# A change to a kernel

A Trainium2 kernel in raw Bass. Each change is traced through the code before it is run; then its result is given, and at the end why.

## The inputs

From the reference program:

~~~python
D_MODEL = 2048
BATCH = 1
SEQ = 512
DEPTH = 1
CHUNK = 64
N_MIXERS = 2
HEAD_DIM = 128
N_HEADS = D_MODEL // HEAD_DIM
Q_BLOCK = 128
POOL_WINDOWS = (2, 4, 8, 16)
N_POOL_GROUPS = len(POOL_WINDOWS)
POOL_GROUP = D_MODEL // N_POOL_GROUPS
D_FF = -(-8 * D_MODEL // (3 * 256)) * 256
N_FOX_LAYERS = (DEPTH + N_MIXERS - 1) // N_MIXERS
N_POOL_LAYERS = DEPTH // N_MIXERS
RMS_EPS = 1e-6
NEG_INF = -1e30
kernel_name = "fox_pool_hybrid_encoder"
_drawn_inputs = setup_inputs
def setup_inputs(seed: int = 0) -> dict:
    key = jax.random.key(seed)
    ks = jax.random.split(key, 13)
    f32 = jnp.float32
    D = D_MODEL
    x = jax.random.normal(ks[0], (BATCH, SEQ, D), f32)
    mix_norm_g = 1.0 + 0.02 * jax.random.normal(ks[1], (DEPTH, D), f32)
    ffn_norm_g = 1.0 + 0.02 * jax.random.normal(ks[2], (DEPTH, D), f32)
    fox_w_in = jax.random.normal(ks[3], (N_FOX_LAYERS, D, 3 * D + N_HEADS), f32) * D ** -0.5
    fox_b_f = 2.0 + 0.5 * jax.random.normal(ks[4], (N_FOX_LAYERS, N_HEADS), f32)
    fox_q_norm_g = 1.0 + 0.02 * jax.random.normal(ks[5], (N_FOX_LAYERS, HEAD_DIM), f32)
    fox_k_norm_g = 1.0 + 0.02 * jax.random.normal(ks[6], (N_FOX_LAYERS, HEAD_DIM), f32)
    fox_w_out = jax.random.normal(ks[7], (N_FOX_LAYERS, D, D), f32) * D ** -0.5
    pool_w = jax.random.normal(ks[8], (N_POOL_LAYERS, N_POOL_GROUPS, POOL_GROUP, POOL_GROUP), f32) * POOL_GROUP ** -0.5
    pool_b = 0.01 * jax.random.normal(ks[9], (N_POOL_LAYERS, D), f32)
    pool_scale = 1.0 + 0.02 * jax.random.normal(ks[10], (N_POOL_LAYERS, D), f32)
    ffn_w_gate_up = jax.random.normal(ks[11], (DEPTH, D, 2 * D_FF), f32) * D ** -0.5
    ffn_w_down = jax.random.normal(ks[12], (DEPTH, D_FF, D), f32) * D_FF ** -0.5
    return {"x": x, "mix_norm_g": mix_norm_g, "ffn_norm_g": ffn_norm_g,
            "fox_w_in": fox_w_in, "fox_b_f": fox_b_f, "fox_q_norm_g": fox_q_norm_g,
            "fox_k_norm_g": fox_k_norm_g, "fox_w_out": fox_w_out,
            "pool_w": pool_w, "pool_b": pool_b, "pool_scale": pool_scale,
            "ffn_w_gate_up": ffn_w_gate_up, "ffn_w_down": ffn_w_down}
def setup_inputs(seed=0):
    import zlib
    import numpy as np
    out = dict(_drawn_inputs(seed))
    spreads = {}
    factors = {'mix_norm_g': 4.2, 'ffn_norm_g': 4.006, 'fox_q_norm_g': 7.391, 'fox_k_norm_g': 8.0}
    for name, (base, spread) in spreads.items():
        noise = np.random.default_rng([zlib.crc32(name.encode()), seed]).standard_normal(out[name].shape)
        drawn = base * np.exp(spread * noise) if base else spread * noise
        out[name] = __import__('jax').numpy.asarray(drawn.astype(out[name].dtype))
    for name, factor in factors.items():
        out[name] = (out[name] * factor).astype(out[name].dtype)
    return out
~~~

## The kernel

This version passes the check below. Parts that the changes do not touch are left out, as marked.

~~~python
from contextlib import ExitStack
import numpy as np
import concourse.bass as bass
from concourse import mybir
P = 128
F32 = mybir.dt.float32
F32R = mybir.dt.float32r
ALU = mybir.AluOpType
ACT = mybir.ActivationFunctionType
AX = mybir.AxisListType
EPS = 1e-6
NEG_INF = -1e30
BIG = 3.0e38
def encoder_layer(nc, x, mix_g, ffn_g, w_in, b_f, g_q, g_k, w_out, w_gu, w_down, y):
    S, D = x.shape
    NH = b_f.shape[1]
    HD = g_q.shape[1]
    FF = w_down.shape[0]
    NT = S // P
    KU = 4
    KG = D // (KU * P)
    NK = D // P
    CW = 512
    HW = S // 2
    ND = D // CW
    NP = FF // CW
    QKV = 3 * HD
    assert NT == 4 and KG == 4 and ND == 4 and HD == P and S == CW and NH == 16 and FF % CW == 0
    U_OUT = KG * NH
    U_FFN = U_OUT + KG * ND
    B_OUT, B_FFN = 4 * NH, 4 * NH + 4 * ND
    OFF = [0, 128, 384, 768]
    SW = 1280
    NSTEP = FF // (2 * P)
    BLOCKS = [8, 7, 7]
    FIRST = [0, 8, 15]
    R_DOWN = NP
    NR = NP + 2 * len(BLOCKS)
    ROUND_K = [8] * NP + [k for k in BLOCKS for _ in range(2)]
    BASE = [sum(2 * k for k in ROUND_K[:r]) for r in range(NR + 1)]
    UNITS = [(r, g, j) for r in range(NR) for g in range(2) for j in range(ROUND_K[r])]
    NU = len(UNITS)
    LANDED, HI_COUNT, T_COUNT = [], [], []
# ... lines 44 to 50 left out
        HI_COUNT.append(his)
    A11, A12, S4, S2, S1, S3, A22, A21 = range(8)
    dram_c = nc.dram_tensor("c_scratch", (NH, S), F32, kind="Internal").ap()
    dram_forms = nc.dram_tensor("forms_scratch", (NSTEP, P, 2, 7, HW), F32, kind="Internal").ap()
    dram_x1 = nc.dram_tensor("x1_scratch", (ND, P, NT, CW), F32, kind="Internal").ap()
    ctx = ExitStack()
    with ctx:
        def at(name, offset, shape, dt=F32):
            return nc.alloc_sbuf_tensor_at(name, shape, dt, offset=offset)
        def sem(name):
            return ctx.enter_context(nc.semaphore(name))
        AREA_A = 16512
        AREA_W = AREA_A + 8 * 14336
        AREA_S = AREA_W + 57344
        AREA_C = AREA_S + 32768
        a_form = at("a_form", AREA_A, [P, 8, 2, 7, HW], F32R)
        work_r = at("work_r", AREA_A, [P, 11 * 512], F32R)
        qT_hi, kT_hi = work_r[:, 0:512], work_r[:, 512:1024]
        qT_lo, kT_lo = work_r[:, 1024:1536], work_r[:, 1536:2048]
        v_hi = work_r[:, 2048:2560].rearrange("p (t c) -> p t c", t=NT)
# ... lines 71 to 95 left out
        fa_x = at("fa_x", AREA_W + 32768 + 16384, [P, 8, HW])
        rows = at("rows", AREA_S, [P, ND, NT, CW])
        fa_a = at("fa_a", AREA_S, [P, 8, HW])
        fa_a_lo = at("fa_a_lo", AREA_S, [P, 8, HW], F32R)
        c_one = at("c_one", AREA_S, [P, 2, CW])
        u_two = at("u_two", AREA_S + 4096, [P, 2, CW])
        fa_b = at("fa_b", AREA_S + 8192, [P, 8, HW])
        fa_b_lo = at("fa_b_lo", AREA_S + 8192, [P, 8, HW], F32R)
        c_neg = at("c_neg", AREA_S + 8192, [P, 2, CW])
        h_top = at("h_top", AREA_S + 16384, [P, 2, CW])
        h_bot = at("h_bot", AREA_S + 20480, [P, 2, CW])
        hs_hi = at("hs_hi", AREA_S + 24576, [P, 7, HW], F32R)
        place = [AREA_C]
        def small(name, shape, dt=F32):
            n = 4
            for s in shape[1:]:
                n *= s
            offset = place[0]
            place[0] += -(-n // 32) * 32
            assert place[0] <= 229344
            return at(name, offset, shape, dt)
# ... lines 117 to 137 left out
        def a_hi(k):
            return act_t[:, k // KU, 0, k % KU, :]
        def a_lo(k):
            return act_t[:, k // KU, 1, k % KU, :]
        G = [ctx.enter_context(nc.psum_tensor(f"gemm{i}", [P, CW], F32)) for i in range(4)]
        X = [ctx.enter_context(nc.psum_tensor(f"aux{i}", [P, CW], F32)) for i in range(4)]
        bank_a, bank_b, bank_c, bank_d = X[0:2], G[0:2], G[2:4], X[2:4]
# ... lines 145 to 174 left out
        x1_stored = [sem(f"x1_stored{d}") for d in range(ND)]
# ... lines 176 to 184 left out
        p6_read, p5_read, p7_read, p4_read = (sem("p6_read"), sem("p5_read"),
                                              sem("p7_read"), sem("p4_read"))
        c22_done, c12_done = sem("c22_done"), sem("c12_done")
        silu_top, silu_bot, hidden_done = sem("silu_top"), sem("silu_bot"), sem("hidden_done")
        hidden_tr, hidden_read = sem("hidden_tr"), sem("hidden_read")
        hs_hi_done, hs_lo_done = sem("hs_hi_done"), sem("hs_lo_done")
        hs_hi_stored, hs_lo_stored = sem("hs_hi_stored"), sem("hs_lo_stored")
        first_ld = [sem(f"first_forms_loaded{j}") for j in range(8)]
        second_ld = [sem(f"second_forms_loaded{j}") for j in range(8)]
        base_done = sem("base_done")
        x1_p12, x4_p1, x2_p5, x4_p7 = sem("x1_p12"), sem("x4_p1"), sem("x2_p5"), sem("x4_p7")
        c_out = sem("c_out")
        f32 = lambda ap: ap.bitcast(F32)
        x_cols = x.rearrange("(t p) (d c) -> d p t c", p=P, c=CW)
        y_cols = y.rearrange("(t p) (d c) -> d p t c", p=P, c=CW)
        rows_flat = rows[:].rearrange("p d t c -> p (d t c)")
        def landed(pair, j, in_proj):
            n = pair + j // 2 + 1
            return 48 * n if in_proj else 16 * n + 32 * (U_OUT // 2)
        def fixed(n):
            return isinstance(n, int)
        def wait_product(engine, r, second, nth):
            last = 7 if second else 5
            if nth == last:
                engine.wait_ge(unit_done, BASE[r] + ROUND_K[r] * (2 if second else 1))
            else:
                engine.wait_ge(product_done, 12 * r + (5 if second else 0) + nth + 1)
        block = ctx.enter_context(nc.Block())
        @block.sync
        def _(sp):
            def load(pair, j, dst, src):
                if not (fixed(pair) and 2 * pair + j < 2):
                    sp.wait_ge(w_lo_done, 2 * (2 * pair + j - 1))
                sp.dma_start(dst, src).then_inc(w_ld[j % 2], 16)
            w_in_v = w_in[:, 0:3 * D].rearrange("(g k p) (s c) -> g p k s c", k=KU, p=P, c=D)
            w_out_v = w_out.rearrange("(g k p) (d c) -> d g p k c", k=KU, p=P, c=CW)
            def load_in(h, kg):
                for s in range(3):
                    load(2 * h, kg, w_raw[:, kg % 2, :, s * HD:(s + 1) * HD],
                         w_in_v[kg, :, :, s, bass.ts(h, HD)])
            def load_c(h):
                if not (fixed(h) and h == 0):
                    sp.wait_ge(bias_done, h)
                sp.dma_start(c_key[:], dram_c[bass.ds(h, 1), :].broadcast_to((P, S)))\
                    .then_inc(ckey_ld, 16)
# ... lines 230 to 250 left out
            def store_x1(d):
                sp.wait_ge(bank_free, B_OUT + NT * (d + 1))
                sp.dma_start(dram_x1[d], rows[:, d]).then_inc(x1_stored[d], 16)
# ... lines 254 to 262 left out
            w_down_v = w_down.rearrange("(g r i p) (c x) -> g i p r c x", r=2, i=2, p=P, c=2)
            def load_forms(b, g, j):
                step = FIRST[b] + j
                sp.wait_ge(hs_hi_stored, 16 * (step + 1))
                sp.wait_ge(hs_lo_stored, 16 * (step + 1))
                if g == 0:
                    sp.dma_start(f32(a_form[:, j, :, 0:3]), dram_forms[step][:, :, 0:3])\
                        .then_inc(first_ld[j], 16)
                else:
                    sp.dma_start(f32(a_form[:, j, :, 3:7]), dram_forms[step][:, :, 3:7])\
                        .then_inc(second_ld[j], 16)
            for n in range(NU):
                r, g, j = UNITS[n]
                s = n % 4
# ... lines 277 to 293 left out
                            .then_inc(f_ld[s], 16)
                if n == 3:
                    store_x1(ND - 1)
                if n >= 4:
                    r0, g0, j0 = UNITS[n - 4]
                    b = (r0 - R_DOWN) // 2 + 1
                    if (r0 == R_DOWN - 1 or r0 > R_DOWN and (r0 - R_DOWN) % 2 == 1) \
                            and b < len(BLOCKS) and j0 < BLOCKS[b]:
                        load_forms(b, g0, j0)
                if n == BASE[R_DOWN] + 8:
                    sp.wait_ge(hidden_tr, 4 * NP)
                    sp.dma_start(rows[:, 2], dram_x1[2]).then_inc(x1_ld[2], 16)
                if n == BASE[R_DOWN] + 9:
                    sp.wait_ge(hs_lo_stored, 16 * (NSTEP - 1))
                    sp.dma_start(rows[:, 0], dram_x1[0]).then_inc(x1_ld[0], 16)
                if n == BASE[R_DOWN] + 18:
                    sp.wait_ge(hs_lo_stored, 16 * NSTEP)
                    sp.dma_start(rows[:, 1], dram_x1[1]).then_inc(x1_ld[1], 16)
                    sp.wait_ge(hs_hi_stored, 16 * NSTEP)
                    sp.dma_start(rows[:, 3], dram_x1[3]).then_inc(x1_ld[3], 16)
            for n in range(2):
                r = NR - 2 + n
                sp.wait_ge(x1_p12, r - R_DOWN + 1)
                sp.dma_start(y_cols[n][:, 0:2], rows[:, n, 0:2]).then_inc(y_stored, 16)
                sp.wait_ge(p5_read, 2 * r + 2)
                sp.dma_start(y_cols[2 + n][:, 2:4], rows[:, 2 + n, 2:4]).then_inc(y_stored, 16)
                sp.wait_ge(c_out, 4 * n + 2)
                sp.dma_start(y_cols[2 + n][:, 0:2], rows[:, 2 + n, 0:2]).then_inc(y_stored, 16)
                for t in range(2):
                    sp.wait_ge(c_out, 4 * n + 3 + t)
                    sp.dma_start(y_cols[n][:, 2 + t], rows[:, n, 2 + t]).then_inc(y_stored, 16)
            sp.wait_ge(y_stored, 16 * 2 * 5)
        def on_its_own(engine):
            engine.sem_inc(waited, 1)
# ... lines 328 to 410 left out
        def _(pe):
            mm = nc.tensor.matmul
            def three(out, a_hi, a_lo, b_hi, b_lo, first, last):
                mm(out, a_hi, b_hi, start=first, stop=False)
                mm(out, a_hi, b_lo, start=False, stop=False)
                return mm(out, a_lo, b_hi, start=False, stop=last)
            def wait_unit(pair, j):
                pe.wait_ge(w_lo_done, 2 * (2 * pair + j) + 2)
# ... lines 419 to 470 left out
            ATTN = {0: [("qk", 0), ("qk", 1)], 1: [("qk", 2)], 2: [("qk", 3)], 4: [("scores",)],
                    9: [("prob",)], 11: [("v",)]}
            ATTN_SECOND = {0: [("qk", 0)], 1: [("qk", 1)], 2: [("qk", 2)], 3: [("qk", 3)],
                           5: [("scores",)], 10: [("prob",)], 12: [("v",)]}
            ATTN_LAST = {0: [("qk", 0), ("qk", 1)], 1: [("qk", 2)], 2: [("qk", 3)], 3: [("scores",)],
# ... lines 476 to 520 left out
            def x_split(kg):
                return lambda k: pe.wait_ge(tr_lo, KU * kg + k + 1)
# ... lines 523 to 536 left out
            def keep_warm(n):
                for _ in range(n):
                    mm(G[1][:], causal_r[:, 0:P], causal_r[:], start=True, stop=True)
# ... lines 540 to 578 left out
            def product(n, form, weights, banks, wait_free, last):
                r, g, j = UNITS[n]
                hi, lo = f_hi[:, n % 3, weights], f_lo[:, n % 4, weights]
                for t in range(2):
                    if j == 0:
                        wait_free(r, t)
                    st_hi = a_form[:, j, 0, form, bass.ts(t, P)]
                    st_lo = a_form[:, j, 1, form, bass.ts(t, P)]
                    mm(banks[t][:], st_hi, hi, start=j == 0, stop=False)
                    mm(banks[t][:], st_hi, lo, start=False, stop=False)
                    i = mm(banks[t][:], st_lo, hi, start=False, stop=j == ROUND_K[r] - 1)
                    if last and t == 1:
                        i.then_inc(unit_done, 1)
                    elif j == ROUND_K[r] - 1:
                        i.then_inc(product_done, 1)
            def free_p1(r, t):
                if r > 0:
                    pe.wait_ge(p6_read, 2 * (r - 1) + t + 1)
            def free_p2(r, t):
                if r > 0:
                    pe.wait_ge(p7_read, 2 * (r - 1) + t + 1)
                else:
                    pe.wait_ge(bank_free, B_FFN)
            def free_p3(r, t):
                if r > 0:
                    pe.wait_ge(p4_read, 2 * (r - 1) + t + 1)
# ... lines 605 to 611 left out
            def free_p6(r, t):
                pe.wait_ge(p1_read, 2 * r + t + 1)
            def free_p7(r, t):
                pe.wait_ge(p2_read, 2 * r + t + 1)
            def free_p4(r, t):
                pe.wait_ge(p3_read, 2 * r + t + 1)
# ... lines 618 to 628 left out
            for n in range(NU):
# ... lines 630 to 632 left out
                if r == 0 and g == 0:
                    pe.wait_ge(aform_lo, j + 1)
                if r >= R_DOWN and (r - R_DOWN) % 2 == 0:
                    pe.wait_ge((second_ld if g else first_ld)[j], 16 * (b + 1))
                if g == 0:
                    product(n, A11, 0, bank_a, free_p1, False)
                    product(n, A12, 1, bank_b, free_p2, False)
# ... lines 640 to 654 left out
        def _(act):
# ... lines 656 to 674 left out
            def transposed_hi(n, kg, i):
                act.wait_ge(tr_done, n + KU * kg + i + 1)
                a.activation(a_hi(KU * kg + i), X[i][:], ACT.Copy,
                             scale=gain[:, n + KU * kg + i:n + KU * kg + i + 1]).then_inc(tr_hi, 1)
            def x_squares(d, t):
                if t == 0:
                    act.wait_ge(x_ld[d], 16)
                squares(NT * d + t, d, t)
            def x1_squares(d, t):
                act.wait_ge(bank_free, B_OUT + NT * d + t + 1)
                squares(NT * ND + NT * d + t, d, t)
            def squares(n, d, t):
                if n >= 2:
                    act.wait_ge(ssx_done, n - 1)
                a.activation(junk_act[:, n % 2], rows[:, d, t, :], ACT.Square, accum_out=ss_x[:, t, d:d + 1])\
                    .then_inc(ssx_done, 1)
            def evac(h, t):
                act.wait_ge(slot_done, 4 * (KG * h + KG - 1) + t + 1)
                a.activation(v_hi[:, t], G[t][:, 2 * HD:QKV], ACT.Copy, scale=rms_x[:, t:t + 1])
                a.activation(qk_raw[:, t, :], G[t][:, 0:2 * HD], ACT.Copy).then_inc(evac_act, 1)
            def qk_split(h):
                act.wait_ge(qk_tr, h + 1)
                a.activation(qT_hi, X[0][:], ACT.Copy, scale=gain_q[:]).then_inc(qk_hi, 1)
                a.activation(kT_hi, X[1][:], ACT.Copy, scale=gain[:, 2 * NK + 1:2 * NK + 2])\
                    .then_inc(qk_hi, 1)
# ... lines 700 to 705 left out
            def prob_split(h):
                for n, (bank, o, w) in enumerate(((X[1], 0, 512), (X[2], 512, 384), (X[3], 896, 384))):
                    act.wait_ge(pT_done, 3 * h + n + 1)
                    a.activation(pT_hi[:, o:o + w], bank[:, 0:w], ACT.Copy).then_inc(pT_hi_done, 1)
            def out_read(h):
                act.wait_ge(o_done, h + 1)
                a.activation(rows_flat[:, bass.ts(h, S)], X[0][:], ACT.Copy).then_inc(o_read, 1)
# ... lines 713 to 818 left out
            def weights_hi(n):
                r, g, j = UNITS[n]
                if n < 2:
                    act.wait_ge(slot_done, 4 * (U_OUT + 15 + n))
                elif n == 2:
                    act.wait_ge(aform_lo, 6)
                else:
                    act.wait_ge(unit_done, n - 2)
                if g == 0:
                    act.wait_ge(f_ld[n % 4], LANDED[n])
                    a.activation(f_hi[:, n % 3, 0:3], f_raw[:, n % 4, 0:3], ACT.Copy).then_inc(f_hi_done, 1)
                else:
                    act.wait_ge(t_step, 3 * T_COUNT[n] + 1)
                    a.activation(f_hi[:, n % 3, 0:2], f_raw[:, n % 4, 0:2], ACT.Copy).then_inc(f_hi_done, 1)
            def weights_hi_rest(n):
                act.wait_ge(t_step, 3 * T_COUNT[n] + 3)
                a.activation(f_hi[:, n % 3, 2:4], f_raw[:, n % 4, 2:4], ACT.Copy).then_inc(f_hi_done, 1)
            def read_p1(r):
                dst = u_two if r < R_DOWN else junk_act
                if r == 0:
                    act.wait_ge(x1_stored[0], 16)
                    act.wait_ge(aform_lo, 7)
                elif r < R_DOWN:
                    act.wait_ge(hs_lo_stored, 16 * (2 * r - 1))
                elif r > R_DOWN:
                    act.wait_ge(x4_p1, r - R_DOWN)
                for t in range(2):
                    wait_product(act, r, False, t)
                    a.activation(dst[:, t], bank_a[t][:], ACT.Copy).then_inc(p1_read, 1)
            def read_p3(r):
                if r == 0:
# ... lines 850 to 853 left out
            def gate_top(r):
                if r == 0:
                    act.wait_ge(rms2_done, 1)
                for t in range(2):
                    act.wait_ge(p2_read, 2 * r + t + 1)
                    a.activation(c_one[:, t], c_one[:, t], ACT.Silu, scale=rms_x[:, t:t + 1])\
                        .then_inc(silu_top, 1)
            def gate_bot(r):
                for t in range(2):
                    act.wait_ge(p4_read, 2 * r + t + 1)
                    a.activation(u_two[:, t], u_two[:, t], ACT.Silu, scale=rms_x[:, 2 + t:3 + t])\
                        .then_inc(silu_bot, 1)
            def hidden_forms(r, i):
                fa = (fa_a, fa_b)[i]
                for half, pair in ((0, slice(0, 8, 7)), (1, slice(1, 7, 5))):
                    act.wait_ge(hidden_tr, 4 * (r - 1) + 2 * i + half + 1)
                    a.activation(fa[:, pair], bank_d[half][:].rearrange("p (b c) -> p b c", b=2), ACT.Copy)\
                        .then_inc(hidden_read, 1)
            def hidden_hi(r, i):
                step = 2 * (r - 1) + i
                act.wait_ge(form_done, 8 + step + 1)
                if step == 0:
                    act.wait_ge(x1_stored[3], 16)
                else:
                    act.wait_ge(hs_hi_stored, 16 * step)
                    act.wait_ge(hs_lo_done, step)
                a.activation(hs_hi[:], (fa_a, fa_b)[i][:, 0:7], ACT.Copy).then_inc(hs_hi_done, 1)
            def store_hi(r, i):
                step = 2 * (r - 1) + i
                act.wait_ge(hs_hi_done, step + 1)
                act.dma_start(dram_forms[step][:, 0], f32(hs_hi[:])).then_inc(hs_hi_stored, 16)
            def store_lo(r, i):
                step = 2 * (r - 1) + i
                act.wait_ge(hs_lo_done, step + 1)
                act.dma_start(dram_forms[step][:, 1], f32((fa_a_lo, fa_b_lo)[i][:, 0:7]))\
                    .then_inc(hs_lo_stored, 16)
            x1_squares(ND - 1, 3)
            weights_hi(0)
            weights_hi(1)
            for n in range(NU):
# ... lines 894 to 896 left out
                if g == 0:
                    if j == 0 and hidden:
                        gate_bot(r - 1)
                    if j == 5 and hidden:
                        store_hi(r, 0)
                else:
                    if j == 1 and hidden:
                        store_hi(r, 1)
                if n + 2 < NU:
                    weights_hi(n + 2)
                if g == 0 and last:
# ... lines 908 to 912 left out
                if g == 0:
# ... lines 914 to 920 left out
                    if j == 3 and hidden:
                        hidden_forms(r, 0)
                    if j == 4 and hidden:
                        hidden_hi(r, 0)
                        hidden_forms(r, 1)
                    if j == 5 and hidden:
                        store_lo(r, 0)
                    if j == 6 and hidden:
                        hidden_hi(r, 1)
                else:
                    if j == 2 and r < R_DOWN:
                        gate_top(r)
                    if j == 5 and hidden:
                        store_lo(r, 1)
        @block.vector
        def _(dve):
            v = nc.vector
# ... lines 938 to 947 left out
            def scaled_lo(out, src, scale, hi):
                return v.scalar_tensor_tensor(out, src, scale, f32(hi), ALU.mult, ALU.subtract)
# ... lines 950 to 954 left out
            def row_sums(n):
                dve.wait_ge(ssx_done, NT * ND * (n + 1))
                v.tensor_reduce(ss_sum[:], ss_x[:], AX.X, ALU.add).then_inc(sum_done, 1)
# ... lines 958 to 1080 left out
            def block_sums(nth, fa):
                v.tensor_tensor(fa[:, S1], fa[:, A21], fa[:, A22], ALU.subtract).then_inc(form_step, 1)
                v.tensor_tensor(fa[:, S3], fa[:, A11], fa[:, A21], ALU.subtract).then_inc(form_step, 1)
                dve.wait_ge(form_step, 3 * nth + 1)
                v.tensor_tensor(fa[:, S2], fa[:, S1], fa[:, A11], ALU.subtract).then_inc(form_step, 1)
                dve.wait_ge(form_step, 3 * nth + 3)
                v.tensor_tensor(fa[:, S4], fa[:, A12], fa[:, S2], ALU.add).then_inc(form_done, 1)
            def form_sums(q, fa):
                dve.wait_ge(xform_read, 2 * q + 2)
                block_sums(q, fa)
            def form_lo(q, fa):
                dve.wait_ge(aform_hi, q + 1)
                v.tensor_tensor(a_form[:, q, 1], fa[:, 0:7], f32(a_form[:, q, 0]), ALU.subtract)\
                    .then_inc(aform_lo, 1)
            def x1_add(d, t):
                if t == 0:
                    dve.wait_ge(x_ld[d], 32)
                dve.wait_ge(slot_done, 4 * (U_OUT + KG * d + KG - 1) + t + 1)
                v.tensor_tensor(rows[:, d, t, :], G[t][:], rows[:, d, t, :], ALU.add).then_inc(bank_free, 1)
# ... lines 1100 to 1134 left out
            def weights_lo(n):
                g = UNITS[n][1]
                dve.wait_ge(f_hi_done, HI_COUNT[n])
                v.tensor_tensor(f_lo[:, n % 4, 0:3 + g], f_raw[:, n % 4, 0:3 + g],
                                f32(f_hi[:, n % 3, 0:3 + g]), ALU.subtract).then_inc(f_lo_done, 1)
            def sums_t1_t3(n):
                dve.wait_ge(f_ld[n % 4], LANDED[n])
                f = f_raw[:, n % 4]
                v.tensor_tensor(f[:, 0:2], f[:, 0:2], f[:, 1:4:2], ALU.add).then_inc(t_step, 1)
            def sums_t2_t4(n):
                f = f_raw[:, n % 4]
                dve.wait_ge(t_step, 3 * T_COUNT[n] + 1)
                v.tensor_tensor(f[:, 3], f[:, 0], f[:, 3], ALU.add).then_inc(t_step, 1)
                dve.wait_ge(t_step, 3 * T_COUNT[n] + 2)
                v.tensor_tensor(f[:, 2], f[:, 3], f[:, 2], ALU.add).then_inc(t_step, 1)
            def read_p2(r):
                for t in range(2):
                    dve.wait_ge(p1_read, 2 * r + t + 1)
                    wait_product(dve, r, False, 2 + t)
                    v.tensor_tensor(c_one[:, t], bank_b[t][:], u_two[:, t], ALU.add).then_inc(p2_read, 1)
            def second_pass_read(r):
                if r == 0:
                    dve.wait_ge(x1_stored[2], 16)
                else:
                    dve.wait_ge(hs_lo_stored, 16 * 2 * r)
                for t in range(2):
                    wait_product(dve, r, True, t)
                    v.tensor_tensor(u_two[:, t], bank_a[t][:], u_two[:, t], ALU.add).then_inc(p6_read, 1)
                for t in range(2):
                    dve.wait_ge(p6_read, 2 * r + t + 1)
                    wait_product(dve, r, True, 2 + t)
                    v.tensor_tensor(h_bot[:, t], bank_d[t][:], u_two[:, t], ALU.subtract).then_inc(p5_read, 1)
                for t in range(2):
                    dve.wait_ge(p5_read, 2 * r + t + 1)
                    wait_product(dve, r, True, 4 + t)
                    v.tensor_tensor(c_neg[:, t], bank_b[t][:], h_bot[:, t], ALU.subtract).then_inc(c22_done, 1)
                    v.tensor_tensor(u_two[:, t], bank_b[t][:], u_two[:, t], ALU.add).then_inc(p7_read, 1)
                for t in range(2):
                    dve.wait_ge(p7_read, 2 * r + t + 1)
                    wait_product(dve, r, True, 6 + t)
                    v.tensor_tensor(u_two[:, t], bank_c[t][:], u_two[:, t], ALU.add).then_inc(p4_read, 1)
# ... lines 1176 to 1186 left out
            def hidden_bot(r):
                for t in range(2):
                    dve.wait_ge(c22_done, 2 * r + t + 1)
                    dve.wait_ge(silu_bot, 2 * r + t + 1)
                    v.scalar_tensor_tensor(h_bot[:, t], c_neg[:, t], rms_neg[:, 2 + t:3 + t], u_two[:, t],
                                           ALU.mult, ALU.mult).then_inc(hidden_done, 1)
            def hidden_sums(r, i):
                step = 2 * (r - 1) + i
                dve.wait_ge(hidden_read, 2 * step + 2)
                block_sums(8 + step, (fa_a, fa_b)[i])
            def hidden_lo(r, i, forms, signals):
                dve.wait_ge(hs_hi_done, 2 * (r - 1) + i + 1)
                out, src = ((fa_a_lo, fa_a), (fa_b_lo, fa_b))[i]
                last = v.tensor_tensor(out[:, forms], src[:, forms], f32(hs_hi[:, forms]), ALU.subtract)
                if signals:
                    last.then_inc(hs_lo_done, 1)
            def add_p2_p3(r):
                n = (r - R_DOWN) % 2
                if r < R_DOWN + 2:
                    dve.wait_ge(x1_ld[n], 16)
                for t in range(2):
                    wait_product(dve, r, False, 2 + t)
                    v.tensor_tensor(rows[:, n, t], bank_b[t][:], rows[:, n, t], ALU.add).then_inc(p2_read, 1)
                if r < R_DOWN + 2:
                    dve.wait_ge(base_done, 2 * n + 2)
                for t in range(2):
                    wait_product(dve, r, False, 4 + t)
                    v.tensor_tensor(rows[:, 2 + n, t], bank_c[t][:], rows[:, 2 + n, t], ALU.add)\
                        .then_inc(p3_read, 1)
            def add_p1(r):
                n = (r - R_DOWN) % 2
                dve.wait_ge(p1_read, 2 * r + 2)
                dve.wait_ge(p2_read, 2 * r + 2)
                x1, x4 = rows[:, n, 0:2], rows[:, 2 + n, 2:4]
                v.tensor_tensor(x1, x1, junk_act[:], ALU.add).then_inc(x1_p12, 1)
                v.tensor_tensor(x4, junk_act[:], x4, ALU.subtract).then_inc(x4_p1, 1)
            def down_read(r):
                n = (r - R_DOWN) % 2
                dve.wait_ge(x4_p1, r - R_DOWN + 1)
                for t in range(2):
                    wait_product(dve, r, True, t)
                    x4 = rows[:, 2 + n, 2 + t]
                    v.tensor_tensor(x4, bank_a[t][:], x4, ALU.add).then_inc(p6_read, 1)
                for t in range(2):
                    wait_product(dve, r, True, 2 + t)
                    x2 = rows[:, n, 2 + t]
                    v.tensor_tensor(x2, bank_d[t][:], x2, ALU.add).then_inc(x2_p5, 1)
                for t in range(2):
                    dve.wait_ge(p6_read, 2 * r + t + 1)
                    wait_product(dve, r, True, 4 + t)
                    x4, x3 = rows[:, 2 + n, 2 + t], rows[:, 2 + n, t]
                    v.tensor_tensor(x4, bank_b[t][:], x4, ALU.add).then_inc(x4_p7, 1)
                    v.tensor_tensor(x3, bank_b[t][:], x3, ALU.add).then_inc(p7_read, 1)
            def add_p4(r):
                n = (r - R_DOWN) % 2
                for t in range(2):
                    dve.wait_ge(x2_p5, 2 * (r - R_DOWN) + t + (1 if r < NR - 1 else 3))
                    wait_product(dve, r, True, 6 + t)
                    x2 = rows[:, n, 2 + t]
                    i = v.tensor_tensor(x2, bank_c[t][:], x2, ALU.add)
                    if r < NR - 1:
                        i.then_inc(p4_read, 1)
                    else:
                        i.then_inc(c_out, 1)
            def finish_x4(r):
                n = (r - R_DOWN) % 2
                for t in range(2):
                    dve.wait_ge(x4_p7, 2 * (r - R_DOWN) + t + 1)
                    x4 = rows[:, 2 + n, 2 + t]
                    v.tensor_tensor(x4, bank_d[t][:], x4, ALU.subtract).then_inc(p5_read, 1)
            def last_sums(r):
                n = (r - R_DOWN) % 2
                for t in range(2):
                    dve.wait_ge(p5_read, 2 * r + t + 1)
                    dve.wait_ge(p7_read, 2 * r + t + 1)
                    x3, x4 = rows[:, 2 + n, t], rows[:, 2 + n, 2 + t]
                    v.tensor_tensor(x3, x3, x4, ALU.add).then_inc(c_out, 1)
            def last_bottom(r):
                n = (r - R_DOWN) % 2
                for t in range(2):
                    x2, x4 = rows[:, n, 2 + t], rows[:, 2 + n, 2 + t]
                    if r < NR - 1:
                        dve.wait_ge(p4_read, 2 * r + t + 1)
                        v.tensor_tensor(x2, x2, x4, ALU.subtract).then_inc(c_out, 1)
                    else:
                        dve.wait_ge(x2_p5, 2 * (r - R_DOWN) + t + 1)
                        v.tensor_tensor(x2, x2, x4, ALU.subtract).then_inc(x2_p5, 1)
            x1_add(ND - 1, 3)
            weights_lo(0)
            for n in range(NU):
                r, g, j = UNITS[n]
                hidden = 1 <= r <= R_DOWN
                last = j == ROUND_K[r] - 1
                sums = n + 2 < NU and UNITS[n + 2][1] == 1
                if sums:
                    sums_t1_t3(n + 2)
                if n + 1 < NU:
                    weights_lo(n + 1)
                if sums:
                    sums_t2_t4(n + 2)
                if g == 0:
                    if r == 0:
# ... lines 1289 to 1296 left out
                    if hidden:
# ... lines 1298 to 1302 left out
                            hidden_bot(r - 1)
                        if j == 3:
                            hidden_sums(r, 0)
                        if j == 4:
                            hidden_lo(r, 0, slice(0, 7), True)
                        if j == 5:
                            hidden_sums(r, 1)
                    if r > R_DOWN:
                        if j == 0:
                            finish_x4(r - 1)
                        if r == NR - 1 and j == 1:
                            last_sums(r - 1)
                        if r == NR - 1 and j == 2:
# ... lines 1316 to 1319 left out
                        else:
                            add_p2_p3(r)
                else:
                    if r >= R_DOWN and j == 1:
                        add_p1(r)
                    if hidden and j == 3:
                        hidden_lo(r, 1, slice(0, 3), False)
                    if hidden and j == 4:
                        hidden_lo(r, 1, slice(3, 7), True)
                    if last and r < R_DOWN:
                        second_pass_read(r)
                    if last and r >= R_DOWN:
                        down_read(r)
                        if r < NR - 1:
                            add_p4(r)
                        else:
                            finish_x4(r)
                            last_sums(r)
                            last_bottom(r)
                            add_p4(r)
_INS = ["x", "mix_norm_g", "ffn_norm_g", "fox_w_in", "fox_b_f", "fox_q_norm_g", "fox_k_norm_g",
        "fox_w_out", "ffn_w_gate_up", "ffn_w_down"]
def kernel(**inputs):
    import concourse.bacc as _bacc
    from concourse.bass_utils import run_bass_kernel_spmd as _run
    nc = _bacc.Bacc("TRN2", target_bir_lowering=False, num_devices=1)
    arrays, aps = {}, {}
    for name in _INS:
        a = np.ascontiguousarray(inputs[name])
        if a.ndim == 3:
            a = a[0]
        arrays[f"in_{name}"] = a
        aps[name] = nc.dram_tensor(f"in_{name}", a.shape, mybir.dt.from_np(a.dtype),
                                   kind="ExternalInput").ap()
    shape = arrays["in_x"].shape
    y = nc.dram_tensor("out_y", shape, F32, kind="ExternalOutput").ap()
    encoder_layer(nc, *[aps[n] for n in _INS], y)
    r = _run(nc, [arrays], core_ids=[0])
    return r.results[0]["out_y"].reshape(inputs["x"].shape)
~~~

## The check

Each version is built for the chip and then run in the instruction-level simulator with its race detector on. The run must end, and the outputs must be finite and agree with the reference within bounds. A version can fail by a data race, a semaphore race, a deadlock, NaN or inf, wrong values, a read of memory that it has not written, or a refusal by the build. The simulator fills memory that was never written with NaN and refuses most reads of bytes that still belong to an earlier tile.

## Change 1, to the kernel above

~~~diff
--- before.py
+++ after.py
@@ -51,7 +51,7 @@
         HI_COUNT.append(his)
     A11, A12, S4, S2, S1, S3, A22, A21 = range(8)
     dram_c = nc.dram_tensor("c_scratch", (NH, S), F32, kind="Internal").ap()
-    dram_forms = nc.dram_tensor("forms_scratch", (NSTEP, P, 2, 7, HW), F32, kind="Internal").ap()
+    dram_forms = nc.dram_tensor("forms_scratch", (NSTEP, P, 7, HW), F32, kind="Internal").ap()
     dram_x1 = nc.dram_tensor("x1_scratch", (ND, P, NT, CW), F32, kind="Internal").ap()
     ctx = ExitStack()
     with ctx:
@@ -64,6 +64,7 @@
         AREA_S = AREA_W + 57344
         AREA_C = AREA_S + 32768
         a_form = at("a_form", AREA_A, [P, 8, 2, 7, HW], F32R)
+        a_raw = [at(f"a_raw{j}", AREA_A + 14336 * j + 7168, [P, 7, HW]) for j in range(8)]
         work_r = at("work_r", AREA_A, [P, 11 * 512], F32R)
         qT_hi, kT_hi = work_r[:, 0:512], work_r[:, 512:1024]
         qT_lo, kT_lo = work_r[:, 1024:1536], work_r[:, 1536:2048]
@@ -96,15 +97,12 @@
         fa_x = at("fa_x", AREA_W + 32768 + 16384, [P, 8, HW])
         rows = at("rows", AREA_S, [P, ND, NT, CW])
         fa_a = at("fa_a", AREA_S, [P, 8, HW])
-        fa_a_lo = at("fa_a_lo", AREA_S, [P, 8, HW], F32R)
         c_one = at("c_one", AREA_S, [P, 2, CW])
         u_two = at("u_two", AREA_S + 4096, [P, 2, CW])
         fa_b = at("fa_b", AREA_S + 8192, [P, 8, HW])
-        fa_b_lo = at("fa_b_lo", AREA_S + 8192, [P, 8, HW], F32R)
-        c_neg = at("c_neg", AREA_S + 8192, [P, 2, CW])
+        c_neg = at("c_neg", AREA_S + 24576, [P, 2, CW])
         h_top = at("h_top", AREA_S + 16384, [P, 2, CW])
         h_bot = at("h_bot", AREA_S + 20480, [P, 2, CW])
-        hs_hi = at("hs_hi", AREA_S + 24576, [P, 7, HW], F32R)
         place = [AREA_C]
         def small(name, shape, dt=F32):
             n = 4
@@ -187,13 +185,13 @@
         c22_done, c12_done = sem("c22_done"), sem("c12_done")
         silu_top, silu_bot, hidden_done = sem("silu_top"), sem("silu_bot"), sem("hidden_done")
         hidden_tr, hidden_read = sem("hidden_tr"), sem("hidden_read")
-        hs_hi_done, hs_lo_done = sem("hs_hi_done"), sem("hs_lo_done")
-        hs_hi_stored, hs_lo_stored = sem("hs_hi_stored"), sem("hs_lo_stored")
+        forms_stored = sem("forms_stored")
         first_ld = [sem(f"first_forms_loaded{j}") for j in range(8)]
         second_ld = [sem(f"second_forms_loaded{j}") for j in range(8)]
+        down_hi, down_lo = sem("down_hi"), sem("down_lo")
         base_done = sem("base_done")
         x1_p12, x4_p1, x2_p5, x4_p7 = sem("x1_p12"), sem("x4_p1"), sem("x2_p5"), sem("x4_p7")
-        c_out = sem("c_out")
+        c_out, x2_x4 = sem("c_out"), sem("x2_x4")
         f32 = lambda ap: ap.bitcast(F32)
         x_cols = x.rearrange("(t p) (d c) -> d p t c", p=P, c=CW)
         y_cols = y.rearrange("(t p) (d c) -> d p t c", p=P, c=CW)
@@ -209,6 +207,16 @@
                 engine.wait_ge(unit_done, BASE[r] + ROUND_K[r] * (2 if second else 1))
             else:
                 engine.wait_ge(product_done, 12 * r + (5 if second else 0) + nth + 1)
+        LOAD_AT, LOAD_NTH = {}, {}
+        for b in range(len(BLOCKS)):
+            r = R_DOWN - 1 + 2 * b
+            second = BASE[r] + ROUND_K[r]
+            for j in range(BLOCKS[b]):
+                LOAD_AT[BASE[r] + 2 * j] = (b, 0, j)
+                LOAD_AT[second + 1 - ROUND_K[r] % 2 + 2 * j] = (b, 1, j)
+        assert len(LOAD_AT) == 2 * NSTEP
+        for n in sorted(LOAD_AT):
+            LOAD_NTH[LOAD_AT[n]] = len(LOAD_NTH)
         block = ctx.enter_context(nc.Block())
         @block.sync
         def _(sp):
@@ -263,14 +271,11 @@
             w_down_v = w_down.rearrange("(g r i p) (c x) -> g i p r c x", r=2, i=2, p=P, c=2)
             def load_forms(b, g, j):
                 step = FIRST[b] + j
-                sp.wait_ge(hs_hi_stored, 16 * (step + 1))
-                sp.wait_ge(hs_lo_stored, 16 * (step + 1))
+                sp.wait_ge(forms_stored, 16 * (step + 1))
                 if g == 0:
-                    sp.dma_start(f32(a_form[:, j, :, 0:3]), dram_forms[step][:, :, 0:3])\
-                        .then_inc(first_ld[j], 16)
+                    sp.dma_start(a_raw[j][:, 0:3], dram_forms[step][:, 0:3]).then_inc(first_ld[j], 16)
                 else:
-                    sp.dma_start(f32(a_form[:, j, :, 3:7]), dram_forms[step][:, :, 3:7])\
-                        .then_inc(second_ld[j], 16)
+                    sp.dma_start(a_raw[j][:, 3:7], dram_forms[step][:, 3:7]).then_inc(second_ld[j], 16)
             for n in range(NU):
                 r, g, j = UNITS[n]
                 s = n % 4
@@ -294,22 +299,19 @@
                             .then_inc(f_ld[s], 16)
                 if n == 3:
                     store_x1(ND - 1)
-                if n >= 4:
-                    r0, g0, j0 = UNITS[n - 4]
-                    b = (r0 - R_DOWN) // 2 + 1
-                    if (r0 == R_DOWN - 1 or r0 > R_DOWN and (r0 - R_DOWN) % 2 == 1) \
-                            and b < len(BLOCKS) and j0 < BLOCKS[b]:
-                        load_forms(b, g0, j0)
+                if n - 4 in LOAD_AT:
+                    load_forms(*LOAD_AT[n - 4])
                 if n == BASE[R_DOWN] + 8:
+                    for d in range(ND):
+                        sp.wait_ge(x1_stored[d], 16)
                     sp.wait_ge(hidden_tr, 4 * NP)
                     sp.dma_start(rows[:, 2], dram_x1[2]).then_inc(x1_ld[2], 16)
                 if n == BASE[R_DOWN] + 9:
-                    sp.wait_ge(hs_lo_stored, 16 * (NSTEP - 1))
+                    sp.wait_ge(forms_stored, 16 * (NSTEP - 1))
                     sp.dma_start(rows[:, 0], dram_x1[0]).then_inc(x1_ld[0], 16)
                 if n == BASE[R_DOWN] + 18:
-                    sp.wait_ge(hs_lo_stored, 16 * NSTEP)
+                    sp.wait_ge(forms_stored, 16 * NSTEP)
                     sp.dma_start(rows[:, 1], dram_x1[1]).then_inc(x1_ld[1], 16)
-                    sp.wait_ge(hs_hi_stored, 16 * NSTEP)
                     sp.dma_start(rows[:, 3], dram_x1[3]).then_inc(x1_ld[3], 16)
             for n in range(2):
                 r = NR - 2 + n
@@ -317,10 +319,13 @@
                 sp.dma_start(y_cols[n][:, 0:2], rows[:, n, 0:2]).then_inc(y_stored, 16)
                 sp.wait_ge(p5_read, 2 * r + 2)
                 sp.dma_start(y_cols[2 + n][:, 2:4], rows[:, 2 + n, 2:4]).then_inc(y_stored, 16)
-                sp.wait_ge(c_out, 4 * n + 2)
+                sp.wait_ge(c_out, 2 * n + 2)
                 sp.dma_start(y_cols[2 + n][:, 0:2], rows[:, 2 + n, 0:2]).then_inc(y_stored, 16)
                 for t in range(2):
-                    sp.wait_ge(c_out, 4 * n + 3 + t)
+                    if n == 0:
+                        sp.wait_ge(x2_x4, t + 1)
+                    else:
+                        sp.wait_ge(c_out, 5 + t)
                     sp.dma_start(y_cols[n][:, 2 + t], rows[:, n, 2 + t]).then_inc(y_stored, 16)
             sp.wait_ge(y_stored, 16 * 2 * 5)
         def on_its_own(engine):
@@ -633,7 +638,7 @@
                 if r == 0 and g == 0:
                     pe.wait_ge(aform_lo, j + 1)
                 if r >= R_DOWN and (r - R_DOWN) % 2 == 0:
-                    pe.wait_ge((second_ld if g else first_ld)[j], 16 * (b + 1))
+                    pe.wait_ge(down_lo, LOAD_NTH[b, g, j] + 1)
                 if g == 0:
                     product(n, A11, 0, bank_a, free_p1, False)
                     product(n, A12, 1, bank_b, free_p2, False)
@@ -839,7 +844,7 @@
                     act.wait_ge(x1_stored[0], 16)
                     act.wait_ge(aform_lo, 7)
                 elif r < R_DOWN:
-                    act.wait_ge(hs_lo_stored, 16 * (2 * r - 1))
+                    act.wait_ge(forms_stored, 16 * (2 * r - 1))
                 elif r > R_DOWN:
                     act.wait_ge(x4_p1, r - R_DOWN)
                 for t in range(2):
@@ -865,28 +870,20 @@
                         .then_inc(silu_bot, 1)
             def hidden_forms(r, i):
                 fa = (fa_a, fa_b)[i]
+                if i == 1 and r > 1:
+                    act.wait_ge(forms_stored, 16 * 2 * (r - 1))
                 for half, pair in ((0, slice(0, 8, 7)), (1, slice(1, 7, 5))):
                     act.wait_ge(hidden_tr, 4 * (r - 1) + 2 * i + half + 1)
                     a.activation(fa[:, pair], bank_d[half][:].rearrange("p (b c) -> p b c", b=2), ACT.Copy)\
                         .then_inc(hidden_read, 1)
-            def hidden_hi(r, i):
+            def store_forms(r, i):
                 step = 2 * (r - 1) + i
                 act.wait_ge(form_done, 8 + step + 1)
-                if step == 0:
-                    act.wait_ge(x1_stored[3], 16)
-                else:
-                    act.wait_ge(hs_hi_stored, 16 * step)
-                    act.wait_ge(hs_lo_done, step)
-                a.activation(hs_hi[:], (fa_a, fa_b)[i][:, 0:7], ACT.Copy).then_inc(hs_hi_done, 1)
-            def store_hi(r, i):
-                step = 2 * (r - 1) + i
-                act.wait_ge(hs_hi_done, step + 1)
-                act.dma_start(dram_forms[step][:, 0], f32(hs_hi[:])).then_inc(hs_hi_stored, 16)
-            def store_lo(r, i):
-                step = 2 * (r - 1) + i
-                act.wait_ge(hs_lo_done, step + 1)
-                act.dma_start(dram_forms[step][:, 1], f32((fa_a_lo, fa_b_lo)[i][:, 0:7]))\
-                    .then_inc(hs_lo_stored, 16)
+                act.dma_start(dram_forms[step], (fa_a, fa_b)[i][:, 0:7]).then_inc(forms_stored, 16)
+            def down_forms_hi(b, g, j):
+                act.wait_ge((second_ld if g else first_ld)[j], 16 * (b + 1))
+                forms = slice(3, 7) if g else slice(0, 3)
+                a.activation(a_form[:, j, 0, forms], a_raw[j][:, forms], ACT.Copy).then_inc(down_hi, 1)
             x1_squares(ND - 1, 3)
             weights_hi(0)
             weights_hi(1)
@@ -897,11 +894,6 @@
                 if g == 0:
                     if j == 0 and hidden:
                         gate_bot(r - 1)
-                    if j == 5 and hidden:
-                        store_hi(r, 0)
-                else:
-                    if j == 1 and hidden:
-                        store_hi(r, 1)
                 if n + 2 < NU:
                     weights_hi(n + 2)
                 if g == 0 and last:
@@ -921,17 +913,16 @@
                     if j == 3 and hidden:
                         hidden_forms(r, 0)
                     if j == 4 and hidden:
-                        hidden_hi(r, 0)
                         hidden_forms(r, 1)
-                    if j == 5 and hidden:
-                        store_lo(r, 0)
+                    if j == 4 and hidden:
+                        store_forms(r, 0)
                     if j == 6 and hidden:
-                        hidden_hi(r, 1)
+                        store_forms(r, 1)
                 else:
                     if j == 2 and r < R_DOWN:
                         gate_top(r)
-                    if j == 5 and hidden:
-                        store_lo(r, 1)
+                if n - 3 in LOAD_AT:
+                    down_forms_hi(*LOAD_AT[n - 3])
         @block.vector
         def _(dve):
             v = nc.vector
@@ -1155,8 +1146,7 @@
             def second_pass_read(r):
                 if r == 0:
                     dve.wait_ge(x1_stored[2], 16)
-                else:
-                    dve.wait_ge(hs_lo_stored, 16 * 2 * r)
+                    dve.wait_ge(x1_stored[3], 16)
                 for t in range(2):
                     wait_product(dve, r, True, t)
                     v.tensor_tensor(u_two[:, t], bank_a[t][:], u_two[:, t], ALU.add).then_inc(p6_read, 1)
@@ -1194,12 +1184,11 @@
                 step = 2 * (r - 1) + i
                 dve.wait_ge(hidden_read, 2 * step + 2)
                 block_sums(8 + step, (fa_a, fa_b)[i])
-            def hidden_lo(r, i, forms, signals):
-                dve.wait_ge(hs_hi_done, 2 * (r - 1) + i + 1)
-                out, src = ((fa_a_lo, fa_a), (fa_b_lo, fa_b))[i]
-                last = v.tensor_tensor(out[:, forms], src[:, forms], f32(hs_hi[:, forms]), ALU.subtract)
-                if signals:
-                    last.then_inc(hs_lo_done, 1)
+            def down_forms_lo(b, g, j):
+                dve.wait_ge(down_hi, LOAD_NTH[b, g, j] + 1)
+                forms = slice(3, 7) if g else slice(0, 3)
+                v.tensor_tensor(a_form[:, j, 1, forms], a_raw[j][:, forms], f32(a_form[:, j, 0, forms]),
+                                ALU.subtract).then_inc(down_lo, 1)
             def add_p2_p3(r):
                 n = (r - R_DOWN) % 2
                 if r < R_DOWN + 2:
@@ -1228,10 +1217,6 @@
                     x4 = rows[:, 2 + n, 2 + t]
                     v.tensor_tensor(x4, bank_a[t][:], x4, ALU.add).then_inc(p6_read, 1)
                 for t in range(2):
-                    wait_product(dve, r, True, 2 + t)
-                    x2 = rows[:, n, 2 + t]
-                    v.tensor_tensor(x2, bank_d[t][:], x2, ALU.add).then_inc(x2_p5, 1)
-                for t in range(2):
                     dve.wait_ge(p6_read, 2 * r + t + 1)
                     wait_product(dve, r, True, 4 + t)
                     x4, x3 = rows[:, 2 + n, 2 + t], rows[:, 2 + n, t]
@@ -1240,14 +1225,24 @@
             def add_p4(r):
                 n = (r - R_DOWN) % 2
                 for t in range(2):
-                    dve.wait_ge(x2_p5, 2 * (r - R_DOWN) + t + (1 if r < NR - 1 else 3))
                     wait_product(dve, r, True, 6 + t)
                     x2 = rows[:, n, 2 + t]
-                    i = v.tensor_tensor(x2, bank_c[t][:], x2, ALU.add)
+                    v.tensor_tensor(x2, bank_c[t][:], x2, ALU.add).then_inc(p4_read, 1)
+            def add_p5(r):
+                n = (r - R_DOWN) % 2
+                for t in range(2):
                     if r < NR - 1:
-                        i.then_inc(p4_read, 1)
-                    else:
-                        i.then_inc(c_out, 1)
+                        dve.wait_ge(p4_read, 2 * r + t + 1)
+                    wait_product(dve, r, True, 2 + t)
+                    x2 = rows[:, n, 2 + t]
+                    v.tensor_tensor(x2, bank_d[t][:], x2, ALU.add).then_inc(x2_p5, 1)
+            def add_last_p4(r):
+                n = (r - R_DOWN) % 2
+                for t in range(2):
+                    dve.wait_ge(x2_x4, 2 + t + 1)
+                    wait_product(dve, r, True, 6 + t)
+                    x2 = rows[:, n, 2 + t]
+                    v.tensor_tensor(x2, bank_c[t][:], x2, ALU.add).then_inc(c_out, 1)
             def finish_x4(r):
                 n = (r - R_DOWN) % 2
                 for t in range(2):
@@ -1264,13 +1259,9 @@
             def last_bottom(r):
                 n = (r - R_DOWN) % 2
                 for t in range(2):
+                    dve.wait_ge(x2_p5, 2 * (r - R_DOWN) + t + 1)
                     x2, x4 = rows[:, n, 2 + t], rows[:, 2 + n, 2 + t]
-                    if r < NR - 1:
-                        dve.wait_ge(p4_read, 2 * r + t + 1)
-                        v.tensor_tensor(x2, x2, x4, ALU.subtract).then_inc(c_out, 1)
-                    else:
-                        dve.wait_ge(x2_p5, 2 * (r - R_DOWN) + t + 1)
-                        v.tensor_tensor(x2, x2, x4, ALU.subtract).then_inc(x2_p5, 1)
+                    v.tensor_tensor(x2, x2, x4, ALU.subtract).then_inc(x2_x4, 1)
             x1_add(ND - 1, 3)
             weights_lo(0)
             for n in range(NU):
@@ -1278,10 +1269,13 @@
                 hidden = 1 <= r <= R_DOWN
                 last = j == ROUND_K[r] - 1
                 sums = n + 2 < NU and UNITS[n + 2][1] == 1
-                if sums:
+                meeting = (g == 0 and j == ROUND_K[r] - 2) or (g == 1 and j == 0)
+                if sums and not meeting:
                     sums_t1_t3(n + 2)
                 if n + 1 < NU:
                     weights_lo(n + 1)
+                if sums and meeting:
+                    sums_t1_t3(n + 2)
                 if sums:
                     sums_t2_t4(n + 2)
                 if g == 0:
@@ -1303,12 +1297,11 @@
                             hidden_bot(r - 1)
                         if j == 3:
                             hidden_sums(r, 0)
-                        if j == 4:
-                            hidden_lo(r, 0, slice(0, 7), True)
                         if j == 5:
                             hidden_sums(r, 1)
                     if r > R_DOWN:
                         if j == 0:
+                            add_p5(r - 1)
                             finish_x4(r - 1)
                         if r == NR - 1 and j == 1:
                             last_sums(r - 1)
@@ -1320,12 +1313,8 @@
                         else:
                             add_p2_p3(r)
                 else:
-                    if r >= R_DOWN and j == 1:
+                    if r >= R_DOWN and j == 4:
                         add_p1(r)
-                    if hidden and j == 3:
-                        hidden_lo(r, 1, slice(0, 3), False)
-                    if hidden and j == 4:
-                        hidden_lo(r, 1, slice(3, 7), True)
                     if last and r < R_DOWN:
                         second_pass_read(r)
                     if last and r >= R_DOWN:
@@ -1333,10 +1322,13 @@
                         if r < NR - 1:
                             add_p4(r)
                         else:
+                            add_p5(r)
                             finish_x4(r)
                             last_sums(r)
                             last_bottom(r)
-                            add_p4(r)
+                            add_last_p4(r)
+                if n - 4 in LOAD_AT:
+                    down_forms_lo(*LOAD_AT[n - 4])
 _INS = ["x", "mix_norm_g", "ffn_norm_g", "fox_w_in", "fox_b_f", "fox_q_norm_g", "fox_k_norm_g",
         "fox_w_out", "ffn_w_gate_up", "ffn_w_down"]
 def kernel(**inputs):
~~~

### Trace

**Step 1. The diff, in order.**
- `dram_forms` loses its hi/lo axis.
- `a_raw[j]` is new, at `AREA_A + 14336*j + 7168`.
- `fa_a_lo`, `fa_b_lo` and `hs_hi` go; `c_neg` moves to `AREA_S + 24576`.
- Four `hs_*` semaphores go; `forms_stored`, `down_hi`, `down_lo`, `x2_x4` come.
- `LOAD_AT` and `LOAD_NTH` are new.
- SP: `load_forms`, the x1 reloads and the y stores wait differently.
- PE waits on `down_lo`.
- ACT: `read_p1` and `hidden_forms` wait on `forms_stored`; `store_forms` and `down_forms_hi` are new.
- DVE: `down_forms_lo`, `add_p5`, `add_last_p4` are new; `last_bottom`, `second_pass_read`, the `sums_t1_t3` order and the `add_p1` place change.

**Step 2. Constants.** FF = 5632, so NP = R_DOWN = 11, NSTEP = 22, NR = 17. ROUND_K is eleven 8s, then 8, 8, 7, 7, 7, 7. BASE[10] = 160, BASE[11] = 176, BASE[12] = 192, BASE[13] = 208, BASE[14] = 222, BASE[15] = 236, NU = 250.

**Step 3. Do the `LOAD_AT` keys collide?** Block 0: 160..174 even and 169..183 odd. Block 1: 192..204 even and 201..213 odd. Block 2: 222..234 even and, since ROUND_K[14] = 7, 229..241 odd. That is 44 keys, as the assert wants. ACT and DVE walk them in ascending order, so `LOAD_NTH + 1` matches each engine's increments.

**Step 4. Does the new load overwrite forms PE still reads?** The old load of form j stood at SP trip BASE+j+4; the new one stands at BASE+2j+4, or later still for the second group. The wait that freed the old one is in left-out lines 277-293, but SP has already passed that earlier trip. First-pass products use forms 0:3, second-pass 3:7, matching the slices.

**Step 5. Do the forms arrive in time?** Block 0: the last first group finishes at DVE trip 178 and PE needs it at 183; the last second group at 187 against 191. Block 1: 208 against 214, 217 against 221. Block 2: 238 against 242, 245 against 249. ACT handles key m at trip m+3, while SP issues it at m+4; `weights_hi(m+5)` comes first on ACT and already needs SP to reach m+5 for a directly loaded unit. The SP waits ask for nothing from that ACT call, so no cycle appears.

**Step 6. Is the in-place split legal?** One form half is 7*256*4 = 7168 bytes, so `a_raw[j]` is exactly `a_form[:, j, 1]`. ACT writes the hi half from it, then DVE waits on `down_hi` and subtracts with output and first input at identical addresses. Both operands to PE are F32R written by compute engines. `down_lo` releases PE.

**Step 7. `c_neg`.** It lies in `rows[:, 3]`. Its first write follows `dve.wait_ge(x1_stored[3], 16)`. It no longer touches `fa_b`, so dropping the `16 * 2 * r` wait in `second_pass_read` leaves only `u_two`, `h_bot` and `c_neg`, none over `fa_b`. Its last reader, `hidden_bot(10)`, precedes `hidden_tr` 44, on which SP waits before reloading rows.

**Step 8. The output sums.** `x2_p5` and `x2_x4` grow in order. `x2_x4` gets 1, 2 at r = 15 and 3, 4 at r = 16, as `add_last_p4` asks. `c_out` gets 2, then 4, then 5 and 6, as SP asks. `add_p5(r-1)` precedes `finish_x4(r-1)`, which frees bank_d with `p5_read`. `add_p1` at j = 4 exists also in seven-unit rounds and precedes `down_read`.

**Step 9. The `meeting` swap.** `weights_lo(n+1)` now comes before `sums_t1_t3(n+2)`. The call site of `weights_hi_rest` is left out, so its exact place cannot be confirmed. `weights_hi(n+1)` itself belongs to the previous ACT trip, and the printed lines show no cycle.

**Step 10. Who orders the stores that share `forms_stored`?** In a hidden round ACT now runs:
- j = 4: `store_forms(r, 0)`, DMA number 2r-1, reading `fa_a`;
- j = 6: `store_forms(r, 1)`, DMA number 2r, reading `fa_b`;
- in `read_p1(r)`: `act.wait_ge(forms_stored, 16 * (2 * r - 1))`, then `u_two` is written over the upper half of `fa_a`.

The call of `read_p1` is left out, but it reads products finished at the last unit, j = 7 of the first pass (under `if g == 0 and last`, by its role), so after j = 6.

For r = 1 the wait is for 16. Could increments of the second store meet it? `store_forms(1, 1)` waits only for `form_done` 10, a DVE event. `hidden_forms(1, 1)` has no `forms_stored` wait as r is not above 1. Nothing waits for the first store before the second is issued. For r = 5 the wait in `hidden_forms` is 128, covering rounds before it, and `read_p1` wants 144 with up to 160 pending. The same gap stands.

The Trainium skill's DMA page says that completion is not FIFO per issuing engine, and that two DMAs in flight sharing one semaphore can fill an intermediate count, because each is up to 16 engine increments. So 16 may be, say, 10 from the first and 6 from the second, with `fa_a` still being read.

**Step 11. Did the removed scheme have this?** There `store_lo(r, 0)` stood at g = 0, j = 5 and `store_lo(r, 1)` at g = 1, j = 5, with `read_p1(r)` between them. Only one could be pending at that wait. The diff brings the second store ahead of it.

**Step 12. A second place.** At SP trip 185, `sp.wait_ge(forms_stored, 16 * (NSTEP - 1))` wants 336. DMA 22 is now issued at ACT unit 182, so 336 can again be made by mixed increments before `rows[:, 0]` is overwritten. The waits for 16 * 22 and `16 * 2 * (r - 1)` are full totals of what is issued then, and are clean.

**Step 13. Weighing.** Arithmetic, layout, load schedule and output counts hold. The forecast rests on `forms_stored`: from round 1, `read_p1` waits for an intermediate count that two unordered store DMAs can both supply. That is a semaphore race, with the write over `fa_a` as its consequence. The remaining chance of a pass lies in the detector accepting same-queue DMAs as ordered.

Verdict before the run: it fails with a semaphore race (chance of passing: 20 in 100).

### Result

The version failed with a semaphore race.

~~~text
SemaphoreRace: Activation (I-10317) waits for semaphore $199 forms_stored >= 16, which can be met by Activation (I-10302) (incremented it to 16) and also by Activation (I-10312) (incremented it to 32): on hardware the wait may pass after either.
~~~

## Trying a fix

Step 10 found this fault: I-10317 is the wait for 16 in `read_p1(1)`, I-10302 and I-10312 are `store_forms(1, 0)` and `store_forms(1, 1)` on $199 `forms_stored`. The repair is one semaphore per buffer, which also mends the wait of step 12.

~~~diff
--- before.py
+++ after.py
@@ -186,5 +186,5 @@
         silu_top, silu_bot, hidden_done = sem("silu_top"), sem("silu_bot"), sem("hidden_done")
         hidden_tr, hidden_read = sem("hidden_tr"), sem("hidden_read")
-        forms_stored = sem("forms_stored")
+        forms_stored = [sem(f"forms_stored{i}") for i in range(2)]
         first_ld = [sem(f"first_forms_loaded{j}") for j in range(8)]
         second_ld = [sem(f"second_forms_loaded{j}") for j in range(8)]
@@ -272,5 +272,5 @@
             def load_forms(b, g, j):
                 step = FIRST[b] + j
-                sp.wait_ge(forms_stored, 16 * (step + 1))
+                sp.wait_ge(forms_stored[step % 2], 16 * (step // 2 + 1))
                 if g == 0:
                     sp.dma_start(a_raw[j][:, 0:3], dram_forms[step][:, 0:3]).then_inc(first_ld[j], 16)
@@ -308,8 +308,8 @@
                     sp.dma_start(rows[:, 2], dram_x1[2]).then_inc(x1_ld[2], 16)
                 if n == BASE[R_DOWN] + 9:
-                    sp.wait_ge(forms_stored, 16 * (NSTEP - 1))
+                    sp.wait_ge(forms_stored[0], 16 * NP)
                     sp.dma_start(rows[:, 0], dram_x1[0]).then_inc(x1_ld[0], 16)
                 if n == BASE[R_DOWN] + 18:
-                    sp.wait_ge(forms_stored, 16 * NSTEP)
+                    sp.wait_ge(forms_stored[1], 16 * NP)
                     sp.dma_start(rows[:, 1], dram_x1[1]).then_inc(x1_ld[1], 16)
                     sp.dma_start(rows[:, 3], dram_x1[3]).then_inc(x1_ld[3], 16)
@@ -845,5 +845,5 @@
                     act.wait_ge(aform_lo, 7)
                 elif r < R_DOWN:
-                    act.wait_ge(forms_stored, 16 * (2 * r - 1))
+                    act.wait_ge(forms_stored[0], 16 * r)
                 elif r > R_DOWN:
                     act.wait_ge(x4_p1, r - R_DOWN)
@@ -872,5 +872,5 @@
                 fa = (fa_a, fa_b)[i]
                 if i == 1 and r > 1:
-                    act.wait_ge(forms_stored, 16 * 2 * (r - 1))
+                    act.wait_ge(forms_stored[1], 16 * (r - 1))
                 for half, pair in ((0, slice(0, 8, 7)), (1, slice(1, 7, 5))):
                     act.wait_ge(hidden_tr, 4 * (r - 1) + 2 * i + half + 1)
@@ -880,5 +880,5 @@
                 step = 2 * (r - 1) + i
                 act.wait_ge(form_done, 8 + step + 1)
-                act.dma_start(dram_forms[step], (fa_a, fa_b)[i][:, 0:7]).then_inc(forms_stored, 16)
+                act.dma_start(dram_forms[step], (fa_a, fa_b)[i][:, 0:7]).then_inc(forms_stored[i], 16)
             def down_forms_hi(b, g, j):
                 act.wait_ge((second_ld if g else first_ld)[j], 16 * (b + 1))
~~~

Each buffer's next store now follows an ACT wait for its previous one: `read_p1(r)` for `fa_a`, `hidden_forms(r + 1, 1)` for `fa_b`. So no count mixes two pending stores, and the SP waits are safe too. Every round adds 16 to each semaphore, 16 * 11 at the end. One more semaphore is taken. The larger risk is a fault hidden so far: the load of forms over halves that PE may still read, or the `meeting` order, both resting on left-out lines. Chance of passing: 80 in 100.

The patched version passed the check.

The run confirms that this race is gone and that no other fault shows, though the patched version was not run on a chip. The patch cures the fault: each semaphore has one store pending at a time, and the second store can still be issued before the first has landed. It gives up one semaphore and no part of the change. The hunks for SP were not tested alone. The `load_forms` waits needed no mending: those of block 0 ask for at most 128 and come after `hidden_forms(9, 1)` has waited for all 256, which SP's wait for `unit_done` 161 at trip 164 implies; those of blocks 1 and 2 come from SP trip 196 on, after the wait for all 22 stores at trip 194. The feared load of forms and the `meeting` order, which the forecast left to left-out lines, raised no failure.

## Why change 1 failed

With both stores of a round pending on one semaphore, a wait that counts only the first one's 16 does not prove that the first has landed. The Trainium skill's DMA page gives the ground: each DMA's increments come from up to 16 engines that finish independently. Before the change `store_lo(r, 1)` came in the second pass, after `read_p1(r)`, so no later store on `hs_lo_stored` had been issued at that wait. On a chip ACT could overwrite `fa_a` during the store and corrupt forms; not run.

The trace in hindsight. The forecast was right, by the real cause. Step 10 decided it. Its placement of the `read_p1` call rested on left-out lines; the message bears it out, since it lets the second store's increments meet the wait.

Step 2 is false in "NU = 250": the six down rounds give 176 + 32 + 56 = 264, and 250 is BASE[16]. The finding does not use it.

The second place, in step 12, follows from the code but is not in the message, and it was not run alone. The patched version lacks it, since `forms_stored[0]` reaches `16 * NP` = 176 only when all eleven even-step stores have landed.

To carry over. When a change merges or moves DMAs that share one semaphore, count at every wait how many increments can already be issued: where the wait is below that total and no earlier wait covers it, raise it to the total, give the DMAs separate semaphores, or issue the uncounted ones only after the counted ones have landed, even when one engine issues them all.
